# A change to a kernel

A Trainium2 kernel in raw Bass. Each change is traced through the code before it is run; then its result is given, and at the end why.

## The inputs

From the reference program:

~~~python
D_MODEL = 1024
BATCH = 1
SEQ = 128
DEPTH = 1
DEC_BATCH = 1
DEC_SEQ = 512
PAST_LEN = 128
GRID_W = 64
EPS = 1e-6
D_A = D_MODEL // 4
NH_A = 4
HD_A = D_A // NH_A
CHUNK = 128
D_B = D_MODEL // 2
HD_B = 64
NH_B = D_B // HD_B
NA_WIN_R = 8
NA_WIN_C = 16
ATTN_SCALE = HD_B ** -0.5
D_C = D_MODEL - D_A - D_B
SSM_CH = 16
SSM_G = D_C // SSM_CH
SSM_P = 64
DT_MIN = 0.001
DT_MAX = 0.1
D_IN = 2 * D_A + 3 * D_B + D_C
IN_SPLITS = (2 * D_A, 2 * D_A + D_B, 2 * D_A + 2 * D_B, 2 * D_A + 3 * D_B)
N_EXPERTS = 64
TOP_K = 8
N_EXP_GROUPS = 8
TOPK_GROUPS = 4
D_EXPERT = 256
D_SHARED = 256
ROUTE_SCALE = 2.5
MOE_BLOCK = 128
kernel_name = 'hybrid_prefix_diffusion_step'
~~~

The reference program's inputs, by name, type and shape:

~~~text
x_prompt: float32 [1, 128, 1024]
x_sample: float32 [1, 512, 1024]
cache_k: float32 [1, 1, 128, 8, 64]
cache_v: float32 [1, 1, 128, 8, 64]
state_ssm_re: float32 [1, 1, 2, 16, 64]
state_ssm_im: float32 [1, 1, 2, 16, 64]
c: float32 [1, 1024]
c_ctx: float32 [1024]
g_pre_mix: float32 [1, 1024]
g_post_mix: float32 [1, 1024]
g_pre_ffn: float32 [1, 1024]
g_post_ffn: float32 [1, 1024]
w_ada: float32 [1, 1024, 6144]
b_ada: float32 [1, 6144]
w_in: float32 [1, 1024, 2304]
w_out: float32 [1, 1024, 1024]
sgu_g: float32 [1, 256]
w_sp: float32 [1, 4, 128, 128]
b_sp: float32 [1, 4, 128]
rpb: float32 [1, 8, 15, 31]
ssm_a_re: float32 [1, 2, 16, 64]
ssm_a_im: float32 [1, 2, 16, 64]
ssm_log_dt: float32 [1, 2, 16]
ssm_b_re: float32 [1, 2, 16, 64, 16]
ssm_b_im: float32 [1, 2, 16, 64, 16]
ssm_c_re: float32 [1, 2, 16, 16, 64]
ssm_c_im: float32 [1, 2, 16, 16, 64]
ssm_d: float32 [1, 256]
w_glu: float32 [1, 256, 256]
b_glu: float32 [1, 256]
w_router: float32 [1, 1024, 64]
b_router: float32 [1, 64]
w_e_gate: float32 [1, 64, 1024, 256]
w_e_up: float32 [1, 64, 1024, 256]
w_e_down: float32 [1, 64, 256, 1024]
w_s_gate: float32 [1, 1024, 256]
w_s_up: float32 [1, 1024, 256]
w_s_down: float32 [1, 256, 1024]
~~~

## The kernel

This version passes the check below. Parts that the changes do not touch are left out, as marked.

~~~python
from contextlib import ExitStack
import numpy as np
import concourse.bass as bass
from concourse import mybir
F32 = mybir.dt.float32
BF16 = mybir.dt.bfloat16
I32 = mybir.dt.int32
ALU = mybir.AluOpType
ACT = mybir.ActivationFunctionType
AX = mybir.AxisListType
P = 128
D = 1024
KD = D // P
LAT, CTX = 512, 128
TOK = LAT + CTX
NT = TOK // P
CTX_T = NT - 1
D_A, D_B, D_C = 256, 512, 256
D_IN = 2 * D_A + 3 * D_B + D_C
# ... lines 20 to 23 left out
QC = P // GR
# ... lines 25 to 30 left out
G, NS, CH = 16, 64, 16
# ... lines 32 to 34 left out
NC = CL + CC
SL = CL + 1 + CC + 1
NR = SL - 1
# ... lines 38 to 53 left out
MASKED = -30000.0
TWO_PI = 2 * np.pi
PI_HI = 6.28125
PI_MID = 0.00193500518798828125
PI_LO = float(TWO_PI - PI_HI - PI_MID)
ROUND = 1.5 * 2.0 ** 23
class Shared:
    pass
class Chain:
    def __init__(self, sem):
        self.sem, self.n = sem, 0
    def on(self, eng):
        self.eng = eng
        return self
    def __call__(self, ins):
        self.n += 1
        ins.then_inc(self.sem, 1)
        self.eng.wait_ge(self.sem, self.n)
def project(nc, k, a):
    bank, ring, hT, ident = k.bank, k.ring, k.hT, k.ident
    scope = ExitStack()
    sem = k.scoped_sem(scope)
    sb = k.scoped(scope)
    X = k.mixed_flat.rearrange("p (t n) -> p t n", t=NT)
    cT = sb("cT", [P, 2, KD])
    cS = sb("cS", [P, KD, 32])
    sel4 = sb("sel4", [P, 2])
    pt = [sb(f"part{i}", [P, 512]) for i in range(2)]
    bT, gT = sb("bT", [P, 2, KD]), sb("gT", [P, KD])
    modT = sb("modT", [P, 2, KD, 2])
    modrow, brow, grow = (sb(n, [2, 2, 512]) for n in ("modrow", "brow", "grow"))
    ss, rms, rstd = (sb(n, [P, NT]) for n in ("ss", "rms", "rstd"))
# ... lines 86 to 92 stand in the diff
    dd, m1, m2 = (sb(n, [P, KC])[:, :] for n in ("dd", "m1", "m2"))
    stats, mv = sb("stats", [P, NT, 6]), sb("mv", [P, NT, 2])
    grms, grstd = (sb(n, [P, NT])[:, :] for n in ("grms", "grstd"))
    bsp_in, iotas, var_ready, grms_ready, vn_ready = sem("bsp_in"), sem("iotas"), sem("var_ready"), sem("grms_ready"), sem("vn_ready")
    wsp_t, wsp_taken, gate_ready = sem("wsp_t"), sem("wsp_taken"), sem("gate_ready")
    rpbT = sb("rpbT", [NH * 15, BW + QC])
    rpb_in, skew_out = k.soft["rpb_in"], k.soft["skew_out"]
    aa = sb("aa", [GD, 2, P])
    h0s = sb("h0s", [GD, P])
    ldt = sb("ldt", [P, GD])
    BA, BB = sb("BA", [P, GD, CH]), sb("BB", [P, GD, CH])
    C1, C2 = sb("C1", [P, GD, CH]), sb("C2", [P, GD, CH])
    Dg = sb("Dg", [CH, G, CH])
    dB = sb("dB", [CH, D_C])
    pr, pim = sb("pr", [P, Q + 1, GD]), sb("pim", [P, Q + 1, GD])
    xpr, xpi = sb("xpr", [P, Q, GD]), sb("xpi", [P, Q, GD])
    wpr, wpi = sb("wpr", [P, Q, GD]), sb("wpi", [P, Q, GD])
    sm = [sb(f"sm{i}", [P, GD]) for i in range(14)]
    A, B = k.ring[3], k.mixed_flat[:, 0:GD * P]
    junk = A[:, 2048:2048 + D]
    cc = [A[:, i * 512:(i + 1) * 512].rearrange("p (q n) -> p q n", q=4) for i in range(2)]
    B1, B2 = (A[:, i * 512:(i + 1) * 512].rearrange("p (g c) -> p g c", c=CH) for i in (2, 3))
    bre_im, bim_re = (z[0:GD, :, :].rearrange("p j n -> p (j n)")[:, 0:2 * NS * CH] for z in (k.qT, k.kT))
    cm = [k.mixed_flat[:, GD * P + i * P:GD * P + (i + 1) * P] for i in range(4)]
    kF, kB = (k.mixed_flat[:, i * 256:(i + 1) * 256].rearrange("p (g c) -> p g c", c=CH) for i in (18, 19))
    c_in, x_in, bT_in = sem("c_in"), [sem(f"x_in{t}") for t in range(NT)], sem("bT_in")
    w_sem = [sem(f"w_in{i}") for i in range(5)]
    cs_zero, cs_ready = sem("cs_zero"), sem("cs_ready")
    acc_ready, acc_taken = sem("acc_ready"), sem("acc_taken")
    row_in, mod_stored = [k.soft[f"row_in{i}"] for i in range(2)], [k.soft[f"mod_stored{i}"] for i in range(2)]
    sq_done, rms_done, xn_ready = sem("sq_done"), sem("rms_done"), sem("xn_ready")
# ... lines 124 to 150 left out
    jobs += [("v", t) for t in range(NT)] + [("pc", t) for t in range(NT)]
    at = {job: n for n, job in enumerate(jobs)}
    NB = 3
    last_of = {("in", 0): ("pa", NT - 1), ("in", 1): ("q", (3, 1)), ("in", 2): ("k", (3, 1)),
               ("in", 3): ("v", NT - 1), ("in", 4): ("pc", NT - 1)}
    before = {what: [w for w, z in loads if z == slot and use_of[w] == use_of[what] - 1] for what, slot in loads}
# ... lines 157 to 162 left out
    def _(sp):
        for v, c in enumerate((a["c_ctx"].rearrange("(p k) -> p k", k=KD), a["c"][0].rearrange("(p k) -> p k", k=KD))):
            sp.dma_start(cT[:, v, :], c).then_inc(c_in, 16)
        def load(*what):
# ... lines 167 to 170 left out
            src = (w_ada if kind == "ada" else w_in)[:, :, 512 * c:512 * c + w]
            sp.dma_start(w1(what)[:, :, 0:w], src).then_inc(w_sem[slot_of[what]], 16)
# ... lines 173 to 182 left out
        def s5_load(dst, src):
            nonlocal n_in
            n_in += 1
            sp.dma_start(dst, src).then_inc(s5_in, 16)
# ... lines 187 to 208 left out
        load("ada", 7)
        load("ada", 8)
        load("ada", 9)
        load("in", 3)
        sp.wait_ge(skew_out, 16 * QC)
        for r in range(GR):
            sp.dma_start(k.skew[r * QC:(r + 1) * QC, :, :],
                         k.skewD[:, :, GR - 1 - r:2 * GR - 1 - r, :].rearrange("c h r j -> c h (r j)")).then_inc(k.skew_in, 16)
        def store(m):
            sp.dma_start(k.matD[m], B if m == 0 else A[:, :]).then_inc(mat_out, 16)
        load("ada", 10)
        sp.wait_ge(XT_taken, GD // 4)
        store(0)
        load("ada", 11)
        sp.wait_ge(K_taken, 1)
        for s in range(Q):
            sp.dma_start(k.lagD[:, :, Q - 1 - s, :], kB[s * CH:(s + 1) * CH, :, :]).then_inc(lag_out, 16)
        for s in range(Q - 1):
            sp.dma_start(k.lagD[:, :, 2 * Q - 2 - s, :], kF[s * CH:(s + 1) * CH, :, :]).then_inc(lag_out, 16)
        for m in (1, 2):
            sp.wait_ge(mats, m)
            store(m)
        load("in", 4)
        sp.wait_ge(rot_ready, 1)
        sp.dma_start(k.rotD[0], A[:, 0:GD * SL]).then_inc(rot_out, 16)
        sp.dma_start(k.rotD[1], B[:, 0:GD * SL]).then_inc(rot_out, 16)
        sp.wait_ge(acc_ready, at[("ada", 11)] + 1)
        sp.wait_ge(v_sent[0], 48)
        sp.wait_ge(v_sent[1], 32)
        grid = k.vD.rearrange("(r c) d -> r c d", c=GW)
        for t in range(4):
# ... lines 240 to 247 stand in the diff
        sp.wait_ge(k.skew_in, 16 * GR)
    @block.gpsimd
    def _(pool):
        pl = k.pool_chain.on(pool)
        pool.memset(cS[:, :, :], 0.0).then_inc(cs_zero, 1)
        pl(pool.memset(ident[:, :], 0.0))
        pl(pool.affine_select(out=ident[:, :], in_=ident[:, :], compare_op=ALU.not_equal, fill=1.0,
                              base=0, pattern=[[-1, P]], channel_multiplier=1))
        pl(pool.memset(sel4[:, :], 0.0))
        for q in range(4):
            pl(pool.affine_select(out=sel4[:, :], in_=sel4[:, :], compare_op=ALU.not_equal, fill=1.0,
                                  base=-32 * q, pattern=[[-1, 2]], channel_multiplier=1))
        pl(pool.memset(k.flip[:, :], 0.0))
        for total in (CL - 1, 2 * (CL + 1) + CC - 1):
            w = k.flip[0:NR, 0:NR]
            pl(pool.affine_select(out=w, in_=w, compare_op=ALU.not_equal, fill=1.0,
                                  base=-total, pattern=[[1, NR]], channel_multiplier=1))
        pl(pool.memset(k.flip80[:, :], 0.0))
        for total in (CL - 1, CL + NC - 1):
            w = k.flip80[0:NC, 0:NC]
            pl(pool.affine_select(out=w, in_=w, compare_op=ALU.not_equal, fill=1.0,
                                  base=-total, pattern=[[1, NC]], channel_multiplier=1))
        pool.memset(k.eps[:, :], EPS).then_inc(k.consts, 1)
        pool.iota(lane_i[:, :], pattern=[[0, 1]], base=0, channel_multiplier=1).then_inc(iotas, 1)
        pool.iota(jj[:, :], pattern=[[1, KC]], base=0, channel_multiplier=0,
                  allow_small_or_imprecise_dtypes=True).then_inc(iotas, 1)
        pl(pool.memset(rpbT[:, :], 0.0))
        pool.dma_start(rpbT[:, SHIFT + QC - 16:SHIFT + QC + 15], a["rpb"][0].rearrange("h r c -> (h r) c")).then_inc(rpb_in, 16)
        pool.wait_ge(rpb_in, 16)
        for c in range(QC):
            pool.dma_start(k.skewD[c].rearrange("h r j -> (h r) j"),
                           rpbT[:, QC - 1 - c:QC - 1 - c + BW]).then_inc(skew_out, 16)
        def fetch(c):
            part = slice(512 * c, 512 * c + 512)
            pool.dma_start(brow[:, c % 2, :], a["b_ada"][0][part].partition_broadcast(2)).then_inc(row_in[c % 2], 16)
            if c // 2 in group_gain:
                half = slice((c % 2) * 512, (c % 2) * 512 + 512)
                pool.dma_start(grow[:, c % 2, :], group_gain[c // 2][0][half].partition_broadcast(2)).then_inc(row_in[c % 2], 16)
# ... lines 286 to 288 left out
        for c in range(4, 12):
            g, par = c // 2, c % 2
            sent[par] += 16 * (1 + (g in group_gain))
            pool.wait_ge(row_in[par], sent[par])
            pool.wait_ge(acc_taken, at[("mod", c)] + 1)
            row, b, gain = modrow[:, par, :], brow[:, par, :], grow[:, par, :]
# ... lines 295 to 299 left out
            pool.dma_start(k.modD[0:2, g, par * 512:par * 512 + 512], row).then_inc(mod_stored[par], 16)
            if c + 2 < 12:
                fetch(c + 2)
        pool.wait_ge(skew_out, 16 * QC)
        for par in range(2):
            pool.wait_ge(mod_stored[par], 64)
    @block.scalar
    def _(act):
# ... lines 308 to 328 left out
        for n, (kind, i) in enumerate(jobs):
            src = bank[n % NB]
            if (kind, i) == ("pa", 3):
                s5_functions()
            if (kind, i) == ("v", 0):
                act.wait_ge(wsp_t, 1)
                act.activation(wspT[:, :, :], bank[7][:, :].rearrange("p (h n) -> p h n", h=NH_A), ACT.Copy).then_inc(wsp_taken, 1)
            if (kind, i) == ("pc", 2):
# ... lines 337 to 339 left out
            if kind == "ada":
# ... lines 341 to 345 left out
                act.activation(pt[i % 2][:, :], src[:, :], ACT.Copy).then_inc(acc_taken, 1)
            elif kind == "mod":
                if i >= 6:
                    act.wait_ge(mod_stored[i % 2], 16 * (i // 2 - 2))
                act.activation(modrow[:, i % 2, :], src[0:2, :], ACT.Copy).then_inc(acc_taken, 1)
            elif kind == "xT":
                t, h = i
                act.activation(hT[:, 4 * h:4 * h + 4, t * P:(t + 1) * P],
                               src[:, :].rearrange("p (k n) -> p k n", k=4), ACT.Copy).then_inc(acc_taken, 1)
            elif kind == "pa":
                act.activation(k.z[:, i, :], src[:, :], ACT.Gelu_apprx_tanh).then_inc(acc_taken, 1)
            elif kind in "qk":
                j, part = i
                dst = k.qT if kind == "q" else k.kT
                tok = slice(0, LAT) if part == 0 else slice(LAT, TOK)
                dst, src = dst[:, j, tok], src[:, 0:(LAT, CTX)[part]]
                if kind == "q" and part == 0:
                    dst = dst.rearrange("p (t r c) -> p r t c", t=4, c=QC)
                    src = src.rearrange("p (r t c) -> p r t c", t=4, c=QC)
                act.activation(dst, src, ACT.Copy, scale=HD ** -0.5 if kind == "q" else 1.0).then_inc(acc_taken, 1)
            elif kind == "kctx":
                act.activation(kctx[:, :], src[:, :], ACT.Copy).then_inc(acc_taken, 1)
                act.wait_ge(acc_taken, n + 1)
                act.dma_start(k.outs["new_k"][0, 0].rearrange("s h d -> s (h d)"), kctx[:, :]).then_inc(kctx_sent, 16)
            elif kind == "v":
                if i == 1:
                    act.wait_ge(kctx_sent, 16)
                if i >= 2:
                    act.wait_ge(v_sent[i % 2], 16 * (i // 2))
                dst = vt[i % 2] if i < CTX_T else k.vctx
                act.activation(dst[:, :], src[:, :], ACT.Copy).then_inc(acc_taken, 1)
                act.wait_ge(acc_taken, n + 1)
                to = k.vD[i * P:(i + 1) * P, :] if i < CTX_T else k.outs["new_v"][0, 0].rearrange("s h d -> s (h d)")
                act.dma_start(to, dst[:, :]).then_inc(v_sent[i % 2], 16)
            elif kind == "pc":
                if i >= 2:
                    act.wait_ge(pc_sent[i % 2], 16 * (i // 2))
                act.activation(pct[i % 2][:, :], src[:, 0:D_C], ACT.Copy).then_inc(acc_taken, 1)
                act.wait_ge(acc_taken, n + 1)
                act.dma_start(k.pcD[i * P:(i + 1) * P, :], pct[i % 2][:, :]).then_inc(pc_sent[i % 2], 16)
        act.wait_ge(kctx_sent, 16)
        act.wait_ge(v_sent[0], 48)
        act.wait_ge(v_sent[1], 32)
    @block.vector
    def _(dve):
        v = k.dve_chain.on(dve)
        tt, ts, stt, cp = dve.tensor_tensor, dve.tensor_scalar, dve.scalar_tensor_tensor, dve.tensor_copy
        dve.wait_ge(rms_done, 1)
        v(dve.reciprocal(rstd[:, :], rms[:, :]))
        for t in range(NT):
            ts(X[:, t, :], X[:, t, :], rstd[:, t:t + 1], None, ALU.mult).then_inc(xn_ready, 1)
        dve.wait_ge(mt_ready, 4)
        dve.wait_ge(bT_in, 32)
        both = [P, 2, KD, 2]
        v(tt(modT[:, :, :, :], bank[7][:, 0:4 * KD].rearrange("p (g k v) -> p g k v", g=2, v=2),
             bT[:, :, :].unsqueeze(3).to_broadcast(both), ALU.add))
        v(stt(modT[:, 1, :, :], modT[:, 1, :, :], 1.0, gT[:, :].unsqueeze(2).to_broadcast([P, KD, 2]), ALU.add, ALU.mult))
        dve.wait_ge(acc_taken, at[("xT", (NT - 1, 1))] + 1)
        for vec, tok in ((1, slice(0, LAT)), (0, slice(LAT, TOK))):
            for kk in range(KD):
                ts(hT[:, kk, tok], hT[:, kk, tok], modT[:, 1, kk, vec:vec + 1], modT[:, 0, kk, vec:vec + 1],
                   ALU.mult, ALU.add).then_inc(h_ready, 1)
        dt, er, ph, mag1, mag8, sn, sh, ar, ai = sm[0], sm[1], sm[2], sm[3], sm[4], sm[5], sm[6], sm[7], sm[8]
        dve.wait_ge(s5_t, 1)
        dve.wait_ge(b_t, 1)
        v(cp(ar[:, :], bank[5][:, 0:GD]))
        v(cp(ai[:, :], bank[5][:, GD:2 * GD]))
        v(cp(k.h0[:, :], bank[5][:, 2 * GD:3 * GD]))
        cp(B1, bank[3].rearrange("p (c g) -> p g c", c=CH))
        early, late = (bank[z][:, lo:lo + n * GD].rearrange("p (c g) -> p g c", g=GD) for z, lo, n in b2_at)
        ts(B2[0:NS, :, 0:B2_EARLY], early[0:NS], -1.0, None, ALU.mult)
        cp(B2[NS:P, :, 0:B2_EARLY], early[NS:P])
        ts(B2[0:NS, :, B2_EARLY:CH], late[0:NS], -1.0, None, ALU.mult)
        v(cp(B2[NS:P, :, B2_EARLY:CH], late[NS:P]))
        dve.wait_ge(dt_raw, 1)
# ... lines 421 to 430 left out
        for i, dst in enumerate((C1, C2)):
            src = bank[6 - i][:, 0:4 * P] if i == 0 else bank[4][:, 0:4 * P]
            src = src.rearrange("p (g c) -> p g c", c=CH)
            ts(dst[0:NS], src[0:NS], 1.0 if i == 0 else -1.0, None, ALU.mult)
            v(ts(dst[NS:P], src[NS:P], -1.0, None, ALU.mult))
# ... lines 436 to 453 left out
        for n in (1, 2, 4):
            b = [z[:, n:n + 1, :].to_broadcast([P, n, GD]) if n > 1 else z[:, 1:2, :] for z in (pr, pim)]
            cmul(pr[:, n + 1:2 * n + 1, :], pim[:, n + 1:2 * n + 1, :], pr[:, 1:n + 1, :], pim[:, 1:n + 1, :],
                 b[0], b[1], n * GD, lambda z: z.rearrange("p (n g) -> p n g", g=GD))
        for src, xp, wp in ((pr, xpr, wpr), (pim, xpi, wpi)):
            cp(xp[:, :, G:GD], src[:, 0:Q, G:GD])
            cp(wp[:, :, 0:G], src[:, 1:Q + 1, 0:G])
            for s in range(Q):
                cp(xp[:, s, 0:G], src[:, Q - 1 - s, 0:G])
                last = cp(wp[:, s, G:GD], src[:, Q - s, G:GD])
# ... lines 464 to 479 left out
        grb, gib = (z[:, :].unsqueeze(2).to_broadcast(full) for z in (gr, gi))
# ... lines 481 to 487 left out
        def matrix(powers_r, powers_i, m1, m2, op):
            for d in range(2):
# ... lines 490 to 493 left out
                br, bi = (z[:, :, g].unsqueeze(3).to_broadcast(shape) for z in (powers_r, powers_i))
                w1_, w2_ = (z[:, g, :].unsqueeze(1).to_broadcast(shape) for z in (m1, m2))
# ... lines 496 to 500 left out
        for g in range(G):
            last = tt(Dg[:, g, :], dB[:, g * CH:(g + 1) * CH], ident[0:CH, 0:CH], ALU.mult)
# ... lines 503 to 524 left out
        while n <= CL:
            m = min(n, CL + 1 - n)
            shape = [P, GD, m]
            br, bi = (z[:, :].unsqueeze(2).to_broadcast(shape) for z in (wr, wi))
# ... lines 529 to 542 left out
        dve.wait_ge(acc_taken, at[("pa", NT - 1)] + 1)
# ... lines 544 to 574 left out
        tt(k.z[:, :, gate], k.z[:, :, gate], k.sgu_b[:, :].unsqueeze(1).to_broadcast([P, NT, D_A]),
# ... lines 576 to 583 left out
    def _(pe):
        n_job = 0
        def begin(kind, i):
            assert jobs[n_job] == (kind, i)
            if n_job >= NB:
                pe.wait_ge(acc_taken, n_job - NB + 1)
# ... lines 590 to 605 left out
        def turned_sum(c):
            pe.wait_ge(acc_taken, at[("ada", c)] + 1)
# ... lines 608 to 612 left out
        def mod(c):
            pe.wait_ge(acc_taken, at[("ada", c)] + 1)
# ... lines 615 to 618 left out
        for t in range(NT):
            pe.wait_ge(xn_ready, t + 1)
            for h in range(2):
                out = begin("xT", (t, h))
                for kk in range(4):
                    last = pe.transpose(out[:, kk * P:(kk + 1) * P], X[:, t, 4 * h + kk:D:KD], ident[:, :])
# ... lines 625 to 633 left out
        for t in range(NT):
            if t == 2:
                pe.wait_ge(s5_in, 16 * NS5)
                for i in range(2):
                    pe.transpose(bank[5][:, i * GD:(i + 1) * GD], aa[:, i, :], ident[0:GD, 0:GD])
                pe.transpose(bank[5][:, 2 * GD:3 * GD], h0s[:, :], ident[0:GD, 0:GD]).then_inc(s5_t, 1)
                for c in range(CH):
                    pe.transpose(bank[3][:, c * GD:(c + 1) * GD], bre_im[:, c:2 * NS * CH:CH], ident[0:GD, 0:GD])
                for c in range(CH):
                    z, lo, _ = b2_at[c >= B2_EARLY]
                    col = lo + (c if c < B2_EARLY else c - B2_EARLY) * GD
                    last = pe.transpose(bank[z][:, col:col + GD], bim_re[:, c:2 * NS * CH:CH], ident[0:GD, 0:GD])
                last.then_inc(b_t, 1)
                for i, out in enumerate((bank[6], bank[4])):
                    for q in range(4):
                        last = pe.transpose(out[:, q * P:(q + 1) * P], cc[i][:, q, :], ident[:, :])
# ... lines 650 to 664 left out
        def s5_turned(part):
            if part == 0:
                pe.wait_ge(X_ready, 1)
            for n in (2 * part, 2 * part + 1):
                if n >= 2:
                    pe.wait_ge(XT_taken, n - 1)
                for g in range(4):
                    last = pe.transpose(bank[3 + n % 2][:, g * P:(g + 1) * P], A[:, (4 * n + g) * P:(4 * n + g + 1) * P],
                                        ident[:, :])
# ... lines 674 to 695 left out
        def channels(w, t):
            out = begin("pc", t)
            for kk in range(KD):
                last = pe.matmul(out[:, 0:D_C], lhsT=hT[:, kk, t * P:(t + 1) * P], rhs=w[:, kk, 0:D_C],
# ... lines 700 to 733 left out
        pe.wait_ge(acc_taken, at[("k", (3, 1))] + 1)
        for j in range(4):
            last = pe.transpose(out[:, j * P:(j + 1) * P], k.kT[:, j, LAT:TOK], ident[:, :])
        end(last)
        for h in range(NH_A):
            last = pe.transpose(bank[7][:, h * P:(h + 1) * P], k.wsp[:, h, :], ident[:, :])
        last.then_inc(wsp_t, 1)
        w = weights("in", 3)
        for t in range(NT):
            out = begin("v", t)
            for kk in range(KD):
                last = pe.matmul(out[:, :], lhsT=hT[:, kk, t * P:(t + 1) * P], rhs=w[:, kk, :],
                                 start=(kk == 0), stop=(kk == KD - 1))
            end(last)
        w = weights("in", 4)
        for t in range(NT):
            channels(w, t)
        pe.wait_ge(wsp_taken, 1)
        pe.wait_ge(vn_ready, 1)
        pe.wait_ge(K_taken, 1)
        for h in range(NH_A):
            pe.matmul(bank[3 + h][:, 0:NT * HD], lhsT=wspT[:, h, :], rhs=k.z[:, :, D_A + h * HD:D_A + (h + 1) * HD],
                      start=True, stop=True).then_inc(gate_ready, 1)
    scope.close()
    k.clear_sems()
def attend(nc, k, a):
    bank, psum, ident = k.bank, k.psum, k.ident
    scope = ExitStack()
    sem = k.scoped_sem(scope)
    sb = k.scoped(scope)
    NKEY = KEYS + P
    Vw = k.Vw
    cks, cvs = sb("cks", [P, D_B]), sb("cvs", [P, D_B])
    ckT = sb("ckT", [P, 4, P])
    skew = k.skew
    bias = [sb(f"bias{i}", [P, 2, 3, KEYS]) for i in range(2)]
# ... lines 770 to 775 stand in the diff
    s_ready, max_ready, exp_ready, prob_ready = sem("s_ready"), sem("max_ready"), sem("exp_ready"), sem("prob_ready")
    t_ready, pT_ready, o_ready, o_taken = sem("t_ready"), sem("pT_ready"), sem("o_ready"), sem("o_taken")
    units = [(hp, None) for hp in range(NH // 2)] + [(hp, t) for hp in range(NH // 2) for t in range(4)]
    NU = len(units)
    lanes = [slice(0, HD), slice(HD, P)]
    block = scope.enter_context(nc.Block())
    def keys(u):
        return P if units[u][1] is None else NKEY
    def both(u):
        return psum[:, 2 * (u % 2):2 * (u % 2) + 2, 0:keys(u)]
    def query_columns(z, t):
        return z.rearrange("p (r c) -> p r c", c=GW)[:, :, QC * t:QC * (t + 1)]
    @block.sync
    def _(sp):
        sp.dma_start(cks[:, :], a["cache_k"][0, 0].rearrange("l h d -> l (h d)")).then_inc(cache_in, 16)
        sp.dma_start(cvs[:, :], a["cache_v"][0, 0].rearrange("l h d -> l (h d)")).then_inc(cache_in, 16)
        for m in range(3):
            sp.dma_start(k.ring[MAT_RING[m]][:, :], k.matD[m]).then_inc(k.mats_in, 16)
# ... lines 794 to 799 stand in the diff
    def _(pool):
        for hp in range(NH // 2):
            if hp >= 2:
                pool.wait_ge(bias_used, 4 * (hp - 1))
            for x in range(2):
                rows = skew[:, 2 * hp + x, :].rearrange("p (r j) -> p r j", j=BW)
                for kind, off in enumerate((SHIFT, SHIFT - QC // 2, SHIFT - QC)):
                    ins = pool.tensor_tensor(bias[hp % 2][:, x, kind, :].rearrange("p (r j) -> p r j", j=KC),
                                             rows[:, :, off:off + KC],
                                             k.maskA[:, kind, :].unsqueeze(1).to_broadcast([P, GR, KC]), ALU.add)
            ins.then_inc(bias_ready, 1)
    @block.scalar
    def _(act):
        act.wait_ge(ck_t, 1)
        act.activation(ckT[:, :, :], bank[7].rearrange("p (h n) -> p h n", h=4), ACT.Copy).then_inc(ck_taken, 1)
        def exps(u):
            act.wait_ge(max_ready, u + 1)
            if u >= 2:
                act.wait_ge(t_ready, u - 1)
            for x in range(2):
                last = act.activation(prob[u % 2][:, x, 0:keys(u)], both(u)[:, x, :], ACT.Exp, bias=nmax[:, u % 2, x:x + 1],
                                      accum_out=psum_[:, u % 2, x:x + 1])
            last.then_inc(exp_ready, 1)
        def transposed(u):
            act.wait_ge(t_ready, u + 1)
            if u >= 2:
                act.wait_ge(o_ready, u - 1)
            act.activation(pT[u % 2][:, :, 0:keys(u)], psum[:, 4:6, 0:keys(u)], ACT.Copy).then_inc(pT_ready, 1)
        def gated(n):
            act.wait_ge(ya_t, n + 1)
            if n < 2:
                act.activation(k.mixedT[:, n, 0:LAT], bank[n], ACT.Copy).then_inc(ya_taken, 1)
            else:
                act.activation(k.mixedT[:, 0:2, LAT:TOK], bank[0][:, 0:2 * P].rearrange("p (c n) -> p c n", c=2),
                               ACT.Copy).then_inc(ya_taken, 1)
        exps(0)
        for u in range(NU):
            if u + 1 < NU:
                exps(u + 1)
            if u == NU - 1:
                gated(0)
                gated(1)
            transposed(u)
        gated(2)
    @block.vector
    def _(dve):
        v = k.dve_chain.on(dve)
        tt, cp = dve.tensor_tensor, dve.tensor_copy
        def top(u):
            hp, t = units[u]
            dve.wait_ge(s_ready, u + 1)
            s = both(u)
            if t is not None:
                dve.wait_ge(bias_ready, hp + 1)
                tt(s[:, :, 0:KEYS], s[:, :, 0:KEYS], bias[hp % 2][:, :, KIND[t], :], ALU.add).then_inc(bias_used, 1)
                dve.wait_ge(bias_used, 4 * hp + t + 1)
            dve.tensor_reduce(nmax[:, u % 2, :], s, axis=AX.X, op=ALU.max, negate=True).then_inc(max_ready, 1)
# ... lines 857 to 864 stand in the diff
            dst = k.mixedT[:, 2 + hp, :]
            dst = dst[:, LAT:TOK] if t is None else query_columns(dst[:, 0:LAT], t)
            src = bank[6 + u % 2][:, 0:P]
            cp(dst, src if t is None else src.rearrange("p (r c) -> p r c", c=QC)).then_inc(o_taken, 1)
        top(0)
        top(1)
        for u in range(NU):
            norm(u)
            if u + 2 < NU:
                top(u + 2)
            if u >= 2:
                out(u - 2)
        out(NU - 2)
        out(NU - 1)
    @block.tensor
    def _(pe):
        def scores(u):
            hp, t = units[u]
            if u >= 2:
                pe.wait_ge(exp_ready, u - 1)
            s = both(u)
            spans = [(0, P)] if t is None else [(0, KEYS), (KEYS, NKEY)]
            for n, (lo, hi) in enumerate(spans):
                for x, lane in enumerate(lanes):
                    q, kk = k.qT[lane, hp, :], k.kT[lane, hp, :]
                    if t is None:
                        q, kk = q[:, LAT:TOK], kk[:, LAT:TOK]
                    else:
                        q = q[:, t * P:(t + 1) * P]
                        kk = ckT[lane, hp, :] if n else \
                            kk[:, 0:LAT].rearrange("p (r c) -> p r c", c=GW)[:, :, KC0[t]:KC0[t] + KC]
                    last = pe.matmul(s[:, x, lo:hi], lhsT=q, rhs=kk, start=True, stop=True)
            last.then_inc(s_ready, 1)
        def turn(u):
            pe.wait_ge(prob_ready, u + 1)
            if u >= 1:
# ... lines 901 to 907 stand in the diff
            pe.wait_ge(pT_ready, u + 1)
            if u >= 2:
                pe.wait_ge(o_taken, u - 1)
            if t == 0 and hp == 0:
                pe.wait_ge(v_in, 16 * 16)
            vals = [k.vctx] if t is None else [Vw[:, t, 0, :], Vw[:, t, 1, :], cvs]
            for n, val in enumerate(vals):
                for x, lane in enumerate(lanes):
                    last = pe.matmul(bank[6 + u % 2][lane, 0:P], lhsT=val[:, (2 * hp + x) * HD:(2 * hp + x + 1) * HD],
                                     rhs=pT[u % 2][:, x, n * P:(n + 1) * P], start=(n == 0), stop=(n == len(vals) - 1))
            last.then_inc(o_ready, 1)
        def gated(n):
            if n < 2:
                for t in range(4):
                    last = pe.transpose(bank[n][:, t * P:(t + 1) * P], k.z[:, t, n * P:(n + 1) * P], ident[:, :])
            else:
                for c in range(2):
                    last = pe.transpose(bank[0][:, c * P:(c + 1) * P], k.z[:, CTX_T, c * P:(c + 1) * P], ident[:, :])
            last.then_inc(ya_t, 1)
        scores(0)
        scores(1)
        pe.wait_ge(cache_in, 32)
        for j in range(4):
            last = pe.transpose(bank[7][:, j * P:(j + 1) * P], cks[:, j * P:(j + 1) * P], ident[:, :])
        last.then_inc(ck_t, 1)
        pe.wait_ge(ck_taken, 1)
        for u in range(NU):
            if u + 2 < NU:
                scores(u + 2)
            if u == NU - 1:
                gated(0)
                gated(1)
# ... lines 940 to 947 left out
def scan(nc, k, a):
    bank, ident, ring = k.bank, k.ident, k.ring
    scope = ExitStack()
    sem = k.scoped_sem(scope)
    sb = k.scoped(scope)
# ... lines 953 to 959 left out
    y2 = sb("y2", [P, Q, D_C])
    yT, sg = k.hT[:, 0:2, :], k.hT[:, 2, :]
    wg = sb("wg", [P, 2, D_C])
# ... lines 963 to 1002 left out
    def _(act):
        act.wait_ge(u_zero, 1)
        for n, (z, g0, m) in enumerate(halves):
            act.wait_ge(u_t, n + 1)
            src = bank[6 + n % 2][:, 0:m * NC].rearrange("p (g c) -> p g c", c=NC)
            dst = (Uf, Ub)[z]
            act.activation(dst[:, g0:g0 + m, 1:CL + 1], src[:, :, 0:CL], ACT.Copy)
            act.activation(dst[:, g0:g0 + m, CL + 2:SL], src[:, :, CL:NC], ACT.Copy).then_inc(u_taken, 1)
        def turned_back(n):
            act.wait_ge(yT_t, n + 1)
            h, t4 = n // 2, 4 * (n % 2)
            src = bank[n % 2][:, 0:4 * NR].rearrange("p (t r) -> p t r", r=NR)
            dst = yT[:, h, :].rearrange("p (r t) -> p t r", t=Q)[:, t4:t4 + 4, :]
            act.activation(dst[:, :, 0:CL], src[:, :, 0:CL], ACT.Copy)
            act.activation(dst[:, :, CL:NC], src[:, :, CL + 1:NR], ACT.Copy).then_inc(yT_taken, 1)
        for m in range(NM):
            n = m % 4
            act.wait_ge(Y_ready, m + 1)
            if m < 4:
                act.activation(yb[0:NR, n * 512:(n + 1) * 512], bank[4 + m % 2][0:NR, :], ACT.Copy).then_inc(Y_taken, 1)
# ... lines 1023 to 1039 left out
    def _(dve):
        v = k.dve_chain.on(dve)
        tt, cp = dve.tensor_tensor, dve.tensor_copy
        dve.memset(decay[:, :, 0:1], 0.0)
        v(dve.memset(decay[:, :, CL + 1:CL + 2], 0.0))
        for lo, n in ((1, CL), (CL + 2, CC)):
            cp(decay[:, :, lo:lo + n], k.decay8[:, :].unsqueeze(2).to_broadcast([P, GD, n]))
# ... lines 1047 to 1079 left out
    def _(pe):
        def channels(n):
# ... lines 1082 to 1084 left out
            for g in range(m):
                chan = k.pc[0:NC, g0 + g, :, :].rearrange("p s c -> p (s c)")
                out = bank[6 + n % 2][:, g * NC:(g + 1) * NC]
                if z == 0:
                    last = pe.transpose(out, chan, ident[0:NC, 0:NC])
# ... lines 1090 to 1092 left out
        def inputs(m):
            i, n = m // 4, m % 4
            d, b = DIRS[i], 2 * (m % 2)
            src = (Uf, Ub)[d]
# ... lines 1097 to 1099 left out
            for g in range(4):
                gd, u = d * G + 4 * n + g, src[:, 4 * n + g, :]
# ... lines 1102 to 1126 left out
        def end_states(i):
            if i:
                pe.wait_ge(st_ready, 1)
            for j, z in enumerate((cH[i], sH[i])):
                last = pe.transpose(bank[6][0:G, j * P:(j + 1) * P], z[:, :, SL - 1], ident[:, :])
            last.then_inc(fin_t, 1)
        def turn_back(n):
# ... lines 1134 to 1136 left out
            for t in range(4):
                last = pe.transpose(bank[n % 2][:, t * NR:(t + 1) * NR], y2[0:NR, t4 + t, h * P:(h + 1) * P],
                                    ident[0:NR, 0:NR])
            last.then_inc(yT_t, 1)
        pe.wait_ge(k.pc_in, 16 * Q)
# ... lines 1142 to 1185 left out
def route(nc, k, a, scope, block):
    sem, bank, ident, ring, hT = k.sem, k.bank, k.ident, k.ring, k.hT
    sb = k.scoped(scope)
# ... lines 1189 to 1221 left out
    after, word = sb("after", [P, NE]), sb("word", [P, U])
# ... lines 1223 to 1228 left out
        sem(n) for n in ("mix_ready", "mix_sq", "mix_sum", "mix_rms", "x1_ready", "x1_sq", "x1_rms"))
# ... lines 1230 to 1232 left out
        sem(n) for n in ("score_ready", "iotas4", "selb_ready", "pos_ready", "word_ready", "table_t"))
    sort_ready, sorted_ready, fresh_ready = sem("sort_ready"), sem("sorted_ready"), sem("fresh_ready")
    gu_ready, silu_ready, hid_ready, hid_t, hidT_ready, dn_ready, dn_taken = (
        sem(n) for n in ("sgu_ready", "ssilu_ready", "shid_ready", "shid_t", "shidT_ready", "sdn_ready", "sdn_taken"))
# ... lines 1237 to 1262 left out
    def _(pool):
# ... lines 1264 to 1302 left out
        for par in range(2):
            pool.wait_ge(h2_sent[par], 16 * ((NT + 1 - par) // 2))
    def shared_out(act, t):
# ... lines 1306 to 1308 left out
        act.activation(hidT[:, :, :], bank[2][:, 0:2 * P].rearrange("p (k n) -> p k n", k=2), ACT.Copy).then_inc(hidT_ready, 1)
        act.wait_ge(dn_ready, t + 1)
        for h in range(2):
            act.activation(k.accs[:, t, h * 512:(h + 1) * 512], bank[4 + h][:, :], ACT.Copy).then_inc(dn_taken, 1)
    @block.scalar
    def _(act):
        for t in range(NT):
# ... lines 1316 to 1326 left out
            for h in range(2):
                act.activation(hT[:, 4 * h:4 * h + 4, t * P:(t + 1) * P],
                               bank[4 + h][:, :].rearrange("p (k n) -> p k n", k=4), ACT.Copy).then_inc(h2_taken, 1)
# ... lines 1330 to 1341 left out
    def _(dve):
        v = k.dve_chain.on(dve)
        tt, ts, stt, cp = dve.tensor_tensor, dve.tensor_scalar, dve.scalar_tensor_tensor, dve.tensor_copy
# ... lines 1345 to 1377 left out
        v(tt(sel[:, :, :], scores[:, :, :], br[:, :].unsqueeze(1).to_broadcast(bcast), ALU.add))
# ... lines 1379 to 1385 left out
        mine, other = grp[:, :, :].unsqueeze(3).to_broadcast(full), grp[:, :, :].unsqueeze(2).to_broadcast(full)
        tt(cmp1[:, :, :, :], other, mine, ALU.is_gt)
        v(tt(cmp2[:, :, :, :], other, mine, ALU.is_equal))
        v(tt(cmp2[:, :, :, :], cmp2[:, :, :, :], low[:, :, :].unsqueeze(1).to_broadcast(full), ALU.mult))
# ... lines 1390 to 1393 left out
        v(dve.copy_predicated(msel[:, :, :].rearrange("p t (g e) -> p (t g) e", e=NE // NG),
                              gmask[:, :].unsqueeze(2).to_broadcast([P, NT * NG, NE // NG]), selg))
# ... lines 1396 to 1408 left out
        v(tt(wts[:, :, :], wts[:, :, :], winv[:, :].unsqueeze(2).to_broadcast(bcast), ALU.mult))
# ... lines 1410 to 1417 left out
        cp(visits_b[:, :], visits[:, NE:NE + 1].to_broadcast([NE, P]))
# ... lines 1419 to 1460 left out
    def _(pe):
# ... lines 1462 to 1471 left out
        def turn(t):
# ... lines 1473 to 1475 left out
            for kk in range(KD):
                last = pe.transpose(bank[4 + kk // 4][:, (kk % 4) * P:(kk % 4 + 1) * P], h2[t % 2][:, kk * P:(kk + 1) * P], ident[:, :])
# ... lines 1478 to 1505 left out
        def rest(t):
# ... lines 1507 to 1509 left out
            for kk in range(2):
                last = pe.transpose(bank[2][:, kk * P:(kk + 1) * P], hid[t % 2][:, kk:F:2], ident[:, :])
# ... lines 1512 to 1537 left out
        def table():
            pe.wait_ge(word_ready, 1)
            for u in range(U):
                last = pe.transpose(bank[3][0:1, u * P:(u + 1) * P], word[:, u:u + 1], ident[:, :])
# ... lines 1542 to 1571 left out
def experts(nc, k, a, scope, block):
    sem, bank, ident = k.sem, k.bank, k.ident
    sb = k.scoped(scope)
# ... lines 1575 to 1589 left out
        sem(n) for n in ("hot_ready", "ids_ready", "found_ready", "toks_ready", "late_ready"))
# ... lines 1591 to 1593 left out
        sem(n) for n in ("gu_ready", "silu_ready", "hid_ready", "hid_t", "hidT_ready"))
    dn_ready, yo_ready, waited = sem("dn_ready"), sem("yo_ready"), sem("waited")
# ... lines 1596 to 1676 left out
    def _(act):
        def turned(it, u):
            act.wait_ge(xg_t, it * U + u + 1)
            act.activation(xT[u % 2], bank[2][:, :], ACT.Copy).then_inc(xT_ready, 1)
# ... lines 1681 to 1684 left out
        def body(it, u, final=False):
            i, par = it * U + u, u % 2
            act.wait_ge(gu_ready, i + 1)
            act.activation(sgate[par], bank[par][:, 0:FH], ACT.Silu).then_inc(silu_ready, 1)
# ... lines 1689 to 1692 left out
            act.activation(yo[u], bank[4 + par][:, :], ACT.Copy, scale=gain[u][:, :]).then_inc(yo_ready, 1)
        every_round(act, body)
    @block.vector
    def _(dve):
        def onehot(it, u):
            i, par = it * U + u, u % 2
# ... lines 1699 to 1702 left out
            slot = k.slots[:, bass.ds(b, SB)].unsqueeze(1).to_broadcast(shape)
            place = k.place[:, bass.ds(e, 1), :].rearrange("p o t -> p (o t)").unsqueeze(2).to_broadcast(shape)
            dve.tensor_copy(info[par][:, :, 5:9], k.wparts[:, :, bass.ds(e, 1), :].rearrange("p t o n -> p t (o n)"))
            dve.tensor_tensor(hot[par][:, :, :], slot, place, ALU.is_equal).then_inc(hot_ready, 1)
        def tokens(it, u):
            i, par = it * U + u, u % 2
            dve.wait_ge(ids_ready, i + 1)
            f = found[par]
# ... lines 1711 to 1722 left out
        for par in range(2):
            dve.tensor_copy(info[par][:, :, 0:5], k.ids[:, :, :])
# ... lines 1725 to 1738 left out
        def body(it, u, final=False):
            i, par = it * U + u, u % 2
            dve.wait_ge(silu_ready, i + 1)
            dve.tensor_tensor(hid[par], sgate[par], bank[par][:, FH:F], ALU.mult).then_inc(hid_ready, 1)
            dve.wait_ge(hid_t, i + 1)
            dve.tensor_copy(hidT[par], bank[7][:, 0:P].rearrange("p (k n) -> p k n", k=2)).then_inc(hidT_ready, 1)
# ... lines 1745 to 1751 left out
    def _(pe):
        def ids(it, u):
            i, par = it * U + u, u % 2
# ... lines 1755 to 1757 left out
            for t in range(NT):
                for h in range(2):
                    last = pe.matmul(bank[6][h * SB:(h + 1) * SB, 0:9], lhsT=hot[par][:, t, :], rhs=info[par][:, t, :],
                                     start=(t == 0), stop=(t == NT - 1))
            last.then_inc(ids_ready, 1)
        def turn(it, u):
# ... lines 1764 to 1767 left out
            for j in range(4):
                last = pe.transpose(bank[2][:, j * P:(j + 1) * P], xg[u][:, j * P:(j + 1) * P], ident[:, :])
            last.then_inc(xg_t, 1)
        def gate_up(it, u):
            i, par = it * U + u, u % 2
# ... lines 1773 to 1777 left out
            for kk in range(KD):
                lhsT = xT[par][:, (kk % 4) * P + (kk // 4) * SB:(kk % 4) * P + (kk // 4 + 1) * SB]
                for h in range(2):
                    last = pe.matmul(bank[par][h * SB:(h + 1) * SB, 0:F].rearrange("p (x f) -> p x f", x=2), lhsT=lhsT,
# ... lines 1782 to 1784 left out
        def body(it, u, final=False):
            i, par = it * U + u, u % 2
# ... lines 1787 to 1790 left out
            pe.transpose(bank[7][:, 0:P], hid[par], ident[:, :]).then_inc(hid_t, 1)
# ... lines 1792 to 1800 left out
            for kk in range(2):
                for h in range(2):
                    last = pe.matmul(bank[4 + par][h * SB:(h + 1) * SB, :], lhsT=hidT[par][:, kk, :],
# ... lines 1804 to 1817 left out
def combine(nc, k, a):
    scope = ExitStack()
    sb = k.scoped(scope)
    gate = k.gates
    bank, ident = k.bank, k.ident
# ... lines 1823 to 1835 left out
    summed, right_ready, left_ready, sums_sq, total_ready, rms_ready, scaled, out_ready = (
        k.sem(n) for n in ("summed", "right_ready", "left_ready", "sums_sq", "total_ready", "rms_ready", "scaled", "out_ready"))
# ... lines 1838 to 1856 left out
    def _(pe):
        for t in range(NT):
            if t >= 2:
                pe.wait_ge(scaled, t - 1)
                pe.wait_ge(sums_sq, 2 * (t - 1))
            spans = [(2 * (t % 2), DV, DV + 512), (2 * (t % 2) + 1, DV + 512, D)]
            for b, lo, hi in spans:
                pe.matmul(bank[b][:, 0:hi - lo], lhsT=ident[:, :], rhs=k.accs[:, t, lo:hi], start=True, stop=False)
            for piece, (first, end) in enumerate(pieces[t]):
                pe.wait_ge(parts_in[t][piece], 16)
                for j in range(first, end):
                    for b, lo, hi in spans:
                        last = pe.matmul(bank[b][:, 0:hi - lo], lhsT=ident[:, :], rhs=stage[t % NS_][:, j * D + lo:j * D + hi],
# ... lines 1870 to 1884 left out
    def _(dve):
# ... lines 1886 to 1904 left out
        def finish(t):
            dve.wait_ge(sums_sq, 2 * t + 2)
            dve.tensor_tensor(total[:, t:t + 1], ss[:, t, 0:1], ss[:, t, 1:2], ALU.add).then_inc(total_ready, 1)
            dve.tensor_tensor(gated[t % 2][:, DV:D], right(t), gate[t == CTX_T][:, DV:D], ALU.mult).then_inc(scaled, 1)
            dve.wait_ge(rms_ready, t + 1)
            v(dve.reciprocal(rstd[:, t:t + 1], rms[:, t:t + 1]))
            dve.wait_ge(scaled, t + 1)
# ... lines 1912 to 1928 left out
def build(nc, ins, outs):
    ctx = ExitStack()
    with ctx:
        def sem(name):
            return ctx.enter_context(nc.semaphore(name))
        def scoped(stack):
            def sb(name, shape, dt=F32):
                return stack.enter_context(nc.sbuf_tensor(name, shape, dt))
            return sb
        def dram(name, shape):
            return nc.dram_tensor(name, shape, F32, kind="Internal").ap()
        k = Shared()
        k.outs = outs
        k.sem, k.scoped = sem, scoped
        local = []
        def scoped_sem(stack):
            def new(name):
                s = stack.enter_context(nc.semaphore(name))
                local.append(s.num)
                return s
            return new
        def clear_sems():
            nums = sorted(local)
            assert nums == list(range(nums[0], nums[-1] + 1))
            with nc.Block() as block:
                @block.sync
                def _(sp):
                    sp.sem_clear(range(nums[0], nums[-1] + 1))
            local.clear()
        k.scoped_sem, k.clear_sems = scoped_sem, clear_sems
        k.psum = ctx.enter_context(nc.psum_tensor("banks", [P, 8, 512], F32))
        k.bank = [k.psum[:, i, :] for i in range(8)]
        k.modD = dram("modD", [2, 6, D])
        k.vD = dram("vD", [LAT, D_B])
        k.pcD = dram("pcD", [TOK, D_C])
        k.lagD = dram("lagD", [CH, G, 2 * Q - 1, CH])
        k.matD = dram("matD", [3, P, GD * P])
        k.rotD = dram("rotD", [2, P, GD * SL])
        k.skewD = dram("skewD", [QC, NH, 15, BW])
        k.h2D = dram("h2D", [2 * TOK, 512])
        k.yD = dram("yD", [2 * TOPK * TOK, 512])
        k.pool_chain, k.act_chain, k.dve_chain = (Chain(sem(n)) for n in ("pool_chain", "act_chain", "dve_chain"))
        k.consts = sem("consts")
        k.mats_in, k.near_in, k.skew_in, k.v_in = sem("mats_in"), sem("near_in"), sem("skew_in"), sem("v_in")
        k.pc_in = sem("pc_in")
# ... lines 1974 to 1980 stand in the diff
        k.ident, k.flip, k.flip80, k.eps = sb("ident", [P, P]), sb("flip", [P, NR]), sb("flip80", [P, NC]), sb("eps", [P, 1])
        k.h0, k.decay8 = sb("h0", [P, GD]), sb("decay8", [P, GD])
        k.hT = sb("hT", [P, KD, TOK])
        k.near = k.hT[:, :, :].rearrange("p k n -> p (k n)")[:, 3 * TOK:3 * TOK + G * P].rearrange("p (g n) -> p g n", g=G)
        k.rings = sb("rings", [P, U, 2 * KD * F])
        k.ring = [k.rings[:, i, :] for i in range(U)]
        k.Vw = k.ring[0].rearrange("p (t h d) -> p t h d", t=4, h=2)
        k.mixedT = sb("mixedT", [P, KD, TOK])
        k.mixed_flat = k.mixedT[:, :, :].rearrange("p k n -> p (k n)")
        k.accs = k.mixed_flat.rearrange("p (t n) -> p t n", t=NT)
        early = ExitStack()
        sb = scoped(early)
        k.pc = sb("pc", [P, G, Q, CH])
        mid = ExitStack()
        sb = scoped(mid)
        k.z = sb("z", [P, NT, 2 * D_A])
        k.qT, k.kT = sb("qT", [P, 4, TOK]), sb("kT", [P, 4, TOK])
        k.vctx = sb("vctx", [P, D_B])
        k.sgu_b, k.wsp = sb("sgu_b", [P, D_A]), sb("wsp", [P, NH_A, P])
        k.maskA, k.skew = sb("maskA", [P, 3, KC]), sb("skew", [P, NH, GR * BW])
        a = ins
        project(nc, k, a)
        attend(nc, k, a)
        mid.close()
        scan(nc, k, a)
        early.close()
        sb = scoped(ctx)
        k.x1 = sb("x1", [P, NT, D])
        k.downs = sb("downs", [P, U, 2 * D])
        k.dn = [k.downs[:, i, :] for i in range(U)]
        k.gates = [sb(f"gates{i}", [P, D]) for i in range(2)]
# ... lines 2012 to 2032 left out
~~~

## The check

Each version is built for the chip and then run in the instruction-level simulator with its race detector on. The run must end, and the outputs must be finite and agree with the reference within bounds. A version can fail by a data race, a semaphore race, a deadlock, NaN or inf, wrong values, a read of memory that it has not written, or a refusal by the build. The simulator fills memory that was never written with NaN and refuses most reads of bytes that still belong to an earlier tile.

## Change 1, to the kernel above

~~~diff
--- before.py
+++ after.py
@@ -86,7 +86,7 @@
     vt = [sb(f"v_tile{i}", [P, D_B]) for i in range(2)]
     kctx = vt[1]
     pct = [sb(f"pc_tile{i}", [P, D_C]) for i in range(2)]
-    pc_sent = [sem(f"pc_sent{i}") for i in range(2)]
+    pc_sent = [k.soft[f"pc_sent{i}"] for i in range(2)]
     bsp, jj = sb("bsp", [P, NH_A]), sb("jj", [P, KC])
     lane_i, cq = sb("lane_i", [P, 1], I32), sb("cq", [P, 1])
     wspT = k.wsp
@@ -240,8 +240,6 @@
             for r in range(4):
                 sp.dma_start(k.Vw[r * KC:(r + 1) * KC, t, :, :],
                              grid[r:GR:4, KC0[t]:KC0[t] + KC, :].rearrange("h c d -> c h d")).then_inc(k.v_in, 16)
-        for par in range(2):
-            sp.wait_ge(pc_sent[par], 16 * ((NT + 1 - par) // 2))
         sp.wait_ge(rot_out, 32)
         sp.wait_ge(lag_out, 16 * (2 * Q - 1))
         sp.wait_ge(mat_out, 48)
@@ -770,6 +768,7 @@
     prob = [sb(f"prob{i}", [P, 2, NKEY]) for i in range(2)]
     pT = [sb(f"pT{i}", [P, 2, NKEY]) for i in range(2)]
     nmax, psum_, pinv = (sb(n, [P, 2, 2]) for n in ("nmax", "psum_", "pinv"))
+    scaled = [sb(f"scaled{i}", [P, 2, P]) for i in range(2)]
     cache_in, v_in = sem("cache_in"), k.v_in
     bias_ready, bias_used = sem("bias_ready"), sem("bias_used")
     ck_t, ck_taken, ya_t, ya_taken = sem("ck_t"), sem("ck_taken"), sem("ya_t"), sem("ya_taken")
@@ -794,6 +793,8 @@
         for s in range(Q):
             sp.dma_start(k.near[s * CH:(s + 1) * CH, :, :].rearrange("p g (t c) -> p g t c", c=CH),
                          k.lagD[:, :, Q - 1 - s:2 * Q - 1 - s, :]).then_inc(k.near_in, 16)
+        for par in range(2):
+            sp.wait_ge(k.soft[f"pc_sent{par}"], 16 * ((NT + 1 - par) // 2))
         for s in range(Q):
             sp.dma_start(k.pc[0:NC, :, s, :], k.pcD.rearrange("(i s) (g c) -> s i g c", s=Q, c=CH)[s]).then_inc(k.pc_in, 16)
     @block.gpsimd
@@ -857,8 +858,10 @@
         def norm(u):
             dve.wait_ge(exp_ready, u + 1)
             v(dve.reciprocal(pinv[:, u % 2, :], psum_[:, u % 2, :]))
-            p = prob[u % 2][:, :, 0:keys(u)]
-            tt(p, p, pinv[:, u % 2, :].unsqueeze(2).to_broadcast([P, 2, keys(u)]), ALU.mult).then_inc(prob_ready, 1)
+            if u >= 2:
+                dve.wait_ge(t_ready, u - 1)
+            tt(scaled[u % 2][:, :, :], ident[:, :].unsqueeze(1).to_broadcast([P, 2, P]),
+               pinv[:, u % 2, :].unsqueeze(2).to_broadcast([P, 2, P]), ALU.mult).then_inc(prob_ready, 1)
         def out(u):
             hp, t = units[u]
             dve.wait_ge(o_ready, u + 1)
@@ -901,7 +904,8 @@
                 pe.wait_ge(pT_ready, u)
             for x in range(2):
                 for n in range(keys(u) // P):
-                    last = pe.transpose(bank[4 + x][:, n * P:(n + 1) * P], prob[u % 2][:, x, n * P:(n + 1) * P], ident[:, :])
+                    last = pe.matmul(bank[4 + x][:, n * P:(n + 1) * P], lhsT=prob[u % 2][:, x, n * P:(n + 1) * P],
+                                     rhs=scaled[u % 2][:, x, :], start=True, stop=True)
             last.then_inc(t_ready, 1)
         def values(u):
             hp, t = units[u]
@@ -1974,7 +1978,7 @@
         k.wout_in = [sem(f"wout_in{i}") for i in range(2)]
         k.gu_in = [sem(f"gu_in{i}") for i in range(U)]
         k.dn_in = [sem(f"dn_in{i}") for i in range(U)]
-        soft = ["rpb_in", "skew_out"] + [f"{n}{i}" for n in ("row_in", "mod_stored") for i in range(2)]
+        soft = ["rpb_in", "skew_out"] + [f"{n}{i}" for n in ("row_in", "mod_stored", "pc_sent") for i in range(2)]
         k.soft = {name: sem(name) for name in soft}
         k.gate_in, k.out_sent = sem("gate_in"), sem("out_sent")
         sb = scoped(ctx)
~~~

### Trace

**Step 1. The hunks in order.**
- `pc_sent` in `project` becomes `k.soft["pc_sent0/1"]`. It outlives the scope and is no longer in the list that `clear_sems` clears.
- The final `sp.wait_ge(pc_sent[par], ...)` pair in `project` is removed. It touches the stores from `pct` to `k.pcD`.
- `attend` gains `scaled0/1`, [P, 2, P] fp32, 1024 bytes per partition each.
- `attend`'s SP stream waits on `pc_sent` after the `k.near` loads and before reading `k.pcD`.
- `norm(u)` no longer scales `prob`. It waits on `t_ready` and writes `scaled[u % 2]` = identity times `pinv`.
- `turn(u)` replaces the transposes into banks 4 and 5 by matmuls of `prob` against `scaled`.
- The `soft` list gains the `pc_sent` names.

**Step 2. Does the product mean the same?** A matmul gives `lhsT.T @ rhs`. With `lhsT` = prob block [query, key] and `rhs` = diag(pinv), output [key, query] is prob[query, key] * pinv[query]. That is the transpose of the scaled probability. Shapes are 128x128 into columns `n*P:(n+1)*P`, at most 384 fp32 in one bank. The source is finite after `Exp`, so zero products stay zero. Values agree up to rounding.

**Step 3. Do several `start=True` matmuls in one bank spoil each other?** For u = 4, three matmuls write columns 0, 128 and 256 of bank 4. The Trainium skill's PSUM page states that `first_mm` clears written bits, not data. Each product is a whole group with no later accumulation, so the earlier columns keep their values. The operands are fp32 in SBUF and the output is PSUM, which TensorE allows.

**Step 4. Handshake on `scaled` and `pinv`.** At u = 0 and 1, `norm` waits only on `exp_ready` 1 and 2, and the slots are fresh. At u = 2, `dve.wait_ge(t_ready, 1)` means that `turn(0)` has read slot 0. At the middle unit u = 10 it waits for 9, so `turn(8)` is done. At the last unit, u = 19 with NU = 20, it waits for 18, so `turn(17)` is done. Each slot is reused only after its reader.
The reciprocal precedes this wait. Can it overwrite `pinv` while the product for u-2 reads it? `exp_ready >= u+1` includes `exps(u)`, which waited on `t_ready >= u-1`; `turn(u-2)` in turn waited on `prob_ready`. The old product has completed, and `v(...)` makes the new reciprocal complete before the new product.

**Step 5. Does PE see completed `prob`, and can this cycle?** `turn(u)` waits on `prob_ready >= u+1`. That increment follows DVE's wait on `exp_ready >= u+1`, whose increment is on the second ACT exponential. ACT is strict FIFO, so both halves are covered. `exps(u)` reuses `prob` after `t_ready >= u-1`. The new wait in `norm(u)` needs only `turn(u-2)`, which needs `norm(u-2)`, an earlier DVE item. No cycle arises.

**Step 6. Counts of the moved semaphore.** The parity 0 stores are tiles 0, 2 and 4, totalling 48. The parity 1 stores are tiles 1 and 3, totalling 32. The new wait asks for `16 * ((5 + 1 - par) // 2)`, which is 48 and 32. Nothing clears these in between, because `k.soft` uses `sem`, not `scoped_sem`. The DRAM read of `k.pcD` is therefore ordered after all five stores. Removing two names from the local list leaves the remaining consecutive allocations consecutive.

**Step 7. What else did the removed wait protect?** The stores read SBUF `pct[i % 2]`, which belongs to `project`'s scope. ACT waits before reuse: i = 2 on `pc_sent[0] >= 16`, i = 3 on `pc_sent[1] >= 16`, i = 4 on `pc_sent[0] >= 32`. This proves stores 0, 1 and 2 only. Store 3 from `pct[1]` and store 4 from `pct[0]` have no waiter in `project` now. ACT's closing waits are `kctx_sent`, `v_sent[0]` and `v_sent[1]`. SP's remaining ones are `rot_out`, `lag_out`, `mat_out` and `skew_in`. Pool's are `skew_out` and `mod_stored`. None is an increment of these two stores. Then `scope.close()` gives up the bytes.

**Step 8. Which `attend` buffer takes those bytes?** Assuming stack placement in printed order, `project` has per partition: `cT` 64, `cS` 1024, `sel4` 8, `part` 4096, `bT` 64, `gT` 32, `modT` 128, the three row buffers 12288, and `ss/rms/rstd` 60. The sum is 17764. `vt` adds 4096, giving 21860. So `pct[0]` is at 21860..22884 and `pct[1]` at 22884..23908, apart from small padding.
`attend` has `cks` and `cvs` 4096 and `ckT` 2048, giving 6144. With GR = 8 and QC = 16, three value blocks make NKEY 384 and KEYS 256. Each `bias` is 2*3*256*4 = 6144, so both end at 18432. `prob0` is 18432..21504 and `prob1` is 21504..24576. Both `pct` buffers lie inside `prob1`.

**Step 9. Is the write of `prob1` ordered after stores 3 and 4?** `exps(1)` handles a context unit with 128 keys. Its x = 0 half writes 21504..22016 and its x = 1 half writes 23040..23552. The first overlaps `pct[0]`, the second `pct[1]`. Before them ACT waits on `ck_t` and `max_ready >= 2`. These come from PE and DVE, and PE's `cache_in` wait covers only the cache loads.
Does the same issuing engine help? ACT issued the stores, but a DMA runs on the SDMA engines and is not finished when the next ACT instruction starts. The Trainium skill's DMA page names the completion semaphore as the ordering a kernel author has. The moved wait sits in SP's stream, and nothing from SP after it reaches ACT before `exps(1)`.
Whether block exit waits for outstanding DMAs is not printed. `k.v_in` loads crossing the same boundary with their own later waits suggest that it is not relied on.

**Step 10. Space.** `attend` reaches 24576 + 6144 for `pT` + 48 + 2048, about 32.8 KB. The printed buffers of `project` already exceed that, so no overflow follows.

**Step 11. Weighing.** The diagonal product, its slots and the DRAM ordering close. The two last `pct` stores remain open against the ACT writes into `prob1`. In time they may well have finished, but no printed wait establishes it, so a detector working by ordering should report a race on SBUF. The doubt lies in the allocator's placement and in what block exit does. The forecast is a data race met at `exps(1)` in `attend`.

Verdict before the run: it fails with a data race (chance of passing: 27 in 100).

### Result

The version failed with a data race.

~~~text
RaceCondition: Single-core race (core 0)
WRITE(prob1) without proper synchronization with prior op READ(pc_tile0) that updates pc_sent0 to 48, but this WRITE only waited on pc_sent0 >= 32. The prior op is SDMA packets on HWDGE queue of Activation (qActDynamicHW) engines 0,1,2,3,4,5,6,7,8,9,10,11,12,13,14,15 (#10 on engine 0).
Prior Instruction I-514 : ACT DMACopy wait:S[acc_taken]>=62 out=[dt.float32@pcD_set+131072:[[256, 128], [1, 256]]] in=[dt.float32@pc_tile0_set:[[256, 128], [1, 256]]] queue=qActDynamicHW mode=Copy oob_is_err=True cce_op=AluOpType.bypass single_packet=False ant_dge_precooked=True  update:S[pc_sent0]+=16
Current Instruction I-1751 : ACT Activation wait:S[max_ready]>=2 out=[dt.float32@prob1_set:[[768, 128], [1, 128]], dt.float32@psum__set+2:[[4, 128], [1, 1]]] in=[dt.float32@banks_set+1024:[[4096, 128], [1, 128]], dt.float32@nmax_set+2:[[4, 128], [1, 1]], 1, 0] func=ActivationFunctionType.Exp 
~~~

## Trying a fix

Steps 7 to 9 found this. The named read is store 4 from `pct[0]`, which raises `pc_sent0` to 48, while ACT knows only 32. The write is the x = 0 half of `exps(1)`. The repair tried here gives ACT both final counts, 48 and 32; store 3 from `pct[1]` is equally open.

~~~diff
--- before.py
+++ after.py
@@ -835,4 +835,6 @@
                                ACT.Copy).then_inc(ya_taken, 1)
         exps(0)
+        for par in range(2):
+            act.wait_ge(k.soft[f"pc_sent{par}"], 16 * ((NT + 1 - par) // 2))
         for u in range(NU):
             if u + 1 < NU:
~~~

ACT is the only writer of `prob1`, and it now holds the full counts 48 and 32 before `exps(1)`. By step 8's layout `prob0` ends below `pct[0]`, so `exps(0)` may stay ahead of the waits. The stores were issued in `project`, so no cycle arises, and SP's own waits still guard `k.pcD`. What is left is a second fault hidden behind this one, in the diagonal product or the enlarged scope; the trace found none there. Chance of passing: 91 in 100.

The patched version passed the check.

The pass confirms that ACT's waits for 48 and 32 close the race; the patched version was not run on a chip. They cure the fault, and the diagonal product stays. Given up is the overlap of the last `pcD` stores with ACT's work from `exps(1)` on; `exps(0)` may still run beside them. That position rests on `prob0` ending below `pct[0]`; a layout in which `prob0` overlapped a `pct` buffer would need the waits before `exps(0)`. No run tested the wait on `pc_sent1` alone.

## Why change 1 failed

The rule comes from the Trainium skill's DMA page: the ordering that a kernel author has after a DMA is its completion semaphore at the full count. Before the change, SP's closing pair of `pc_sent` waits in `project` protected both `pct` buffers ahead of `scope.close()`. In `attend` the same pair orders the read of `k.pcD`, but not ACT's writes into the released SBUF.

A chip could be harmed: a late store could send exponentials into `k.pcD`. How often this would happen was not measured.

The trace in hindsight. Steps 7 to 9 decided it, and they hold. The result settles step 9's doubt about block exit, which the checker does not credit as waiting for this DMA, and the overlap that step 8 placed on `pct[0]`. Step 8 had assumed stack order and took `KEYS` as 256 from constants left out; the row step of 768 printed for `prob1` agrees with `NKEY` 384. The overlap of store 3's `pct[1]` with `prob1` is likely but not named by the message; the patched version orders both stores before `exps(1)`.

To carry over. When a DMA completion wait is moved past a scope's close, list both ends of the transfer: besides the read of the destination, the first reuse of the freed SBUF source, by whichever engine reuses it, must also be ordered after the transfer's read of it (for example by that engine's own wait, or by another engine's wait that is itself ordered before the reuse, such as one before the scope's block ends, as in the kernel before the change).
